# A change to a kernel

A Trainium2 kernel in raw Bass. Each change is traced through the code before it is run; then its result is given, and at the end why.

## The inputs

From the reference program:

~~~python
D_MODEL = 1024
BATCH = 1
SEQ = 512
DEPTH = 2
CHUNK = 64
N_A = DEPTH // 2
N_B = DEPTH - N_A
CONV_WIDTH = 3
N_HEADS = 16
HEAD_DIM = D_MODEL // N_HEADS
D_FF = -(-8 * D_MODEL // (3 * 256)) * 256
Q_BLOCK = 128
N_MOD = 6
LN_EPS = 1e-5
DEEPNORM_ALPHA = (2.0 * DEPTH) ** 0.25
DEEPNORM_BETA = (8.0 * DEPTH) ** -0.25
DEPTH_2 = 1
MLA_HEADS = 4
QK_NOPE = 128
QK_ROPE = 64
V_HEAD = 128
Q_LORA = 256
KV_LORA = 256
QK_HEAD = QK_NOPE + QK_ROPE
MLA_WIDTH = MLA_HEADS * V_HEAD
HG_HEADS = 4
HG_DK = 128
HG_DV = 128
HG_FDIM = HG_HEADS * HG_DK
HG_WIDTH = HG_HEADS * HG_DV
D_MIX = MLA_WIDTH + HG_WIDTH
D_FF_2 = -(-8 * D_MODEL // (3 * 256)) * 256
PLE_DIM = 256
ROPE_THETA = 10000.0
EPS = 1e-6
IN_SIZES = (Q_LORA, KV_LORA, QK_ROPE, HG_FDIM, HG_FDIM, HG_FDIM, HG_WIDTH, HG_WIDTH)
D_IN = sum(IN_SIZES)
IN_SPLITS = tuple(int(v) for v in np.cumsum(IN_SIZES)[:-1])
_drawn_inputs = setup_inputs
def setup_inputs(seed=0):
    out = dict(first_inputs(seed))
    for name, value in second_inputs(seed + 1).items():
        if name != "x":
            out[name + "_2"] = value
    return out
def setup_inputs(seed=0):
    import zlib
    import numpy as np
    out = dict(_drawn_inputs(seed))
    spreads = {}
    factors = {'b_ada': 3.555,
     'b_ada_kv': 8.0,
     'w_k': 3.313,
     'w_f': 8.0,
     'b_f': 4.729,
     'attn_w_q': 3.316,
     'g_qa_2': 8.0,
     'g_kva_2': 8.0,
     'g_qn_2': 8.0,
     'g_kn_2': 8.0,
     'lb_param_2': 64.0,
     'g_ple_2': 200.0,
     'g_hgo_2': 8.0,
     'g_ffn_2': 7.414,
     'p_2': 3.195,
     'w_ple_gate_2': 4.554,
     'w_ple_proj_2': 3.2}
    for name, (base, spread) in spreads.items():
        noise = np.random.default_rng([zlib.crc32(name.encode()), seed]).standard_normal(out[name].shape)
        drawn = base * np.exp(spread * noise) if base else spread * noise
        out[name] = __import__('jax').numpy.asarray(drawn.astype(out[name].dtype))
    for name, factor in factors.items():
        out[name] = (out[name] * factor).astype(out[name].dtype)
    return out
~~~

## The kernel

This version passes the check below. Parts that the changes do not touch are left out, as marked.

~~~python
from contextlib import ExitStack
from itertools import zip_longest
import numpy as np
import concourse.bass as bass
from concourse import mybir
F32 = mybir.dt.float32
F32R = mybir.dt.float32r
I32 = mybir.dt.int32
ALU = mybir.AluOpType
ACT = mybir.ActivationFunctionType
P = 128
S = 512
D = 1024
DT = D // P
# ... lines 15 to 18 left out
FOX_HEADS, FOX_DIM = 16, 64
MLA_HEADS, NOPE, ROPE = 4, 128, 64
QK_HEAD = NOPE + ROPE
HG_HEADS, CHUNK = 4, 64
NCH = S // CHUNK
MASKED = -1e30
COL = 256
# ... lines 26 to 29 left out
C_IDENT, C_ONES, C_MEAN, C_MASK, C_TRIF, C_TRIB, C_ROT, C_RESET, C_FREQ, C_HALF = 0, 128, 256, 384, 512, 576, 640, 768, 1280, 1281
# ... lines 31 to 67 left out
    def mark(self, signal, *event):
        signal.n += signal.by
        if self.counting:
            self.table[event] = (signal, signal.n)
        return signal.sem, signal.by
# ... lines 73 to 76 left out
    def due(self, seen, *events):
        if self.counting:
            return []
        need = {}
        for event in events:
            if event is not None:
                s, n = self.table[event]
                if n > max(seen.get(s, 0), need.get(s, 0)):
                    need[s] = n
        seen.update(need)
        return [(s.sem, n) for s, n in need.items()]
# ... lines 88 to 99 left out
def program(nc, t, out):
    with ExitStack() as ctx:
        marks = Marks()
        mark, due = marks.mark, marks.due
        signal = lambda name, by=1: marks.counter(ctx.enter_context(nc.semaphore(name)), by)
# ... lines 105 to 114 left out
        bank_full, turned_full, sums_full = signal("bank_full"), signal("turned_full"), signal("sums_full")
        scores_full, values_full = signal("scores_full"), signal("values_full")
        hi_cut, act_moved, act_curve = signal("hi_cut"), signal("act_moved"), signal("act_curve")
        act_operand, act_state = signal("act_operand"), signal("act_state")
        lo_cut, dve_bank, dve_stream = signal("lo_cut"), signal("dve_bank"), signal("dve_stream")
        dve_small, dve_operand, dve_mods = signal("dve_small"), signal("dve_operand"), signal("dve_mods")
# ... lines 121 to 138 left out
        X = tiles(x_home, DT)
        oh, off = at("operand_hi", DT * S, F32R)
        ol = at("operand_lo", DT * S, F32R)[0]
        H_hi, H_lo = tiles(oh, DT), tiles(ol, DT)
        a_home = at("operand_scratch", 2 * DT * S, F32, off)[0]
        A = tiles(a_home, 2 * DT)
# ... lines 145 to 150 left out
        E = tiles(e_home, 22)
# ... lines 152 to 157 left out
        vecs = at("vectors", 256, F32)[0]
        mods = at("modulations", 14 * DT, F32)[0]
        cols, off = at("columns", 256, F32)
        norm_w = at("norm_weights", 4 * DT, F32R, off + 160 * 4)[0][:, :].rearrange("p (k c) -> p k c", c=4)
        c_act = at("c_act", 8, F32)[0]
        diag = at("diagonals", TT * P, F32)[0]
        stat = at("stats", 256, F32)[0]
        lows = at("lower_bounds", 64, F32)[0]
        decay = at("decay", 64, F32)[0]
        B = [ctx.enter_context(nc.psum_tensor(f"bank{i}", [P, S], F32)) for i in range(8)]
        ident, ones, mean_w = (cst[:, c:c + P] for c in (C_IDENT, C_ONES, C_MEAN))
# ... lines 169 to 205 left out
        plan, place_of, where = [], [], {}
# ... lines 207 to 230 left out
        for c0 in span(0, D):
# ... lines 232 to 243 left out
        def put_heads(name, w, first, second):
            n, src = MLA_HEADS * (first + second), w.rearrange("(k p) (h n) -> k p h n", p=P, h=MLA_HEADS)
            pieces = []
# ... lines 247 to 256 left out
        for name, c0 in (("z_fb", Z0 + 2 * 512), ("z_g", Z0 + 4 * 512)):
# ... lines 258 to 263 left out
        CQ, CKV = where["mla_q"][0], where["mla_kv"][0]
        bank_line, four = [], 0
        fox_first, fox_last = where["fox_k"][1], where["fox_v"][-1]
        mla_first, mla_last = where["z_q"][1], where["z_g"][-1]
# ... lines 268 to 282 left out
        def emptied(pos):
# ... lines 284 to 298 left out
        x_total, x_squares = E[12], E[17]
        sq_ring = E[20:22]
        full_ring = E[13:16]
        gate_ring, prod_ring = E[12:16], E[16:20]
        u_ring, conv_ring = E[18:20], E[16:18]
        LN_NAME = ("ln1_g", "ln1_b", 0), ("ln2_g", "ln2_b", 0), ("ln1_g", "ln1_b", DT), ("ln2_g", "ln2_b", DT)
        summed = lambda n: DT if n < 3 else SUMMED
        LN_STREAM = (("conv_out", 1), ("ffn0_down1", 2), ("fox_o", 1), ("ffn1_down1", 2))
        NORM_FIRST = tuple((where[a][0], where[b][n]) for a, b, n in (("ffn0_gate0", "ffn0_up0", 0), ("fox_q", "fox_q", 1),
# ... lines 308 to 314 stand in the diff
                   (("w_ada", 1, 4), ("w_ada", 1, 3)))
        Q, K = G[0:8], G[12:20]
        FOX_PAIRS = FOX_HEADS // 2
        v_nat = [g_home[:, n * S:n * S + D] for n in (8, 10, 20, 22)]
        O_hi, O_lo = G_hi[0:8], G_lo[0:8]
        fox_probs = lambda hh, i: E[4 * hh + i][:, 0:(i + 1) * P]
        fox_fb = lambda p, hh: E[8 + 2 * (p % 2) + hh]
        fox_probt = lambda hh: E[12 + 4 * hh:16 + 4 * hh]
        probt_view = lambda hh: view(e_home, 12 + 4 * hh, TT, S)
        minus_f, pair_raw = E[20], E[0]
# ... lines 325 to 342 left out
        def lin(n):
            FOX.extend(u for _, u in zip(range(n), units))
# ... lines 345 to 382 left out
        UNITS = MLA_HEADS // 2 * TT
# ... lines 384 to 393 left out
        class Scan:
            def __init__(self, way, tiles_, even, odd, n):
                self.way, self.fwd, self.n = way, way == 0, n
                self.kk, self.bs, self.eq, self.ek, self.el, self.am = tiles_
                self.even, self.odd = even, odd
                self.gates = ff if self.fwd else fbw
                self.decay, self.total = decay[:, 16 * n:16 * n + 8], decay[:, 16 * n + 8:16 * n + 16]
                self.last = CHUNK - 1 if self.fwd else 0
                self.mid = CHUNK // 2 - 1 if self.fwd else CHUNK // 2
# ... lines 403 to 416 stand in the diff
        z_units = [("lin", i, b, k) for i in range(mla_first, mla_last + 1) for b in range(2) for k in range(DT)]
        MIXER, units = [], iter(z_units)
        def lin(n):
            MIXER.extend(u for _, u in zip(range(n), units))
        back = {h: [("rec", stage, 1, h) for stage in REC + NORM] for h in range(HG_HEADS)}
        LAG = 6
        def back_slot(n):
            for h in reversed(range(HG_HEADS)):
                if 0 <= n - LAG * h < len(back[h]):
                    MIXER.append(back[h][n - LAG * h])
        slot = 0
# ... lines 428 to 435 stand in the diff
                        MIXER.append(piece)
                elif early:
# ... lines 438 to 443 stand in the diff
        for piece in (("turn", UNITS - 1, 0), ("turn", UNITS - 1, 1), ("values", UNITS - 1), ("out", UNITS - 1)):
            MIXER.append(piece)
            back_slot(slot)
            slot += 1
        mix_units = iter([("mix", c, b, k) for k in range(DT - 2) for c in range(2) for b in range(2)])
        while slot < LAG * (HG_HEADS - 1) + len(back[0]):
            back_slot(slot)
            slot += 1
# ... lines 452 to 455 left out
        def sync_program(e):
            seen = {}
            loaded = {"w": 0, "mod": 0}
            def load_w(i):
                if i >= N or i < loaded["w"]:
                    return
                loaded["w"] += 1
                if i >= 3:
                    for s in due(seen, ("hi", i - 3), ("lo", i - 3)):
                        e.wait_ge(*s)
                for dst, src in plan[i][3]:
                    e.dma_start(dst(w_raw[i % 3]), src).then_inc(*mark(w_landed[i % 3], "w", i))
# ... lines 468 to 499 left out
            for i in range(3):
                load_w(i)
            load_mod(FIRST_STEPS)
            for i in range(N):
                if i == where["z_cq"][0]:
                    for s in due(seen, ("rms_low", 0, DT - 1)):
                        e.wait_ge(*s)
                    e.dma_start(pos_i, t["positions_2"].to_broadcast((P, S))).then_inc(*mark(pos_landed, "pos"))
                    for s in due(seen, ("x_normed", DT - 1), ("rms_full", 0, DT - 1), ("rms_sq", 0, DT - 1)):
# ... lines 509 to 515 stand in the diff
                    for s in due(seen, ("rms_low", 1, DT - 1)):
                        e.wait_ge(*s)
                    e.dma_start(view(e_home, 0, TT, 2 * P), t["p_2"].rearrange("l a (i p) d -> p (l a i) d", p=P)).then_inc(
                        *mark(p_landed, "p"))
                load_w(i + 3)
                if i == where["z_ff"][0]:
                    for s in due(seen, ("keys_moved",)):
                        e.wait_ge(*s)
                    e.dma_start(key_scales.rearrange("h (i p) -> (h i) p", p=P), diag[0:HT, 0:P]).then_inc(*mark(keys_stored, "keys_stored"))
# ... lines 525 to 544 left out
        def tensor_program(e):
            seen = {}
            def mod_sum(seg):
# ... lines 548 to 551 left out
                ins.then_inc(*mark(sums_full, "mod_sum", seg))
# ... lines 553 to 556 left out
            def product(i, hi, lo, hi_of, lo_of, start=True, stop=True, order=None, before=(), tiles_of=None):
                _, kt, n, _ = plan[i]
                wh, wl, pos = w_tile(i, False), w_tile(i, True), place_of[i]
                order = list(order or range(kt))
                for k in order:
                    for b in range(n // P):
                        bank, c = bank_at(pos + b)[:, :], slice(b * P, (b + 1) * P)
                        first, last = start and k == order[0], k == order[-1]
                        for s in due(seen, ("hi", i), hi_of(k), emptied(pos + b) if first else None,
                                     *(before if first else ())):
                            e.wait_ge(*s)
                        e.matmul(bank, wh[:, k, c], hi[k], start=first, stop=False)
                        for s in due(seen, ("lo", i)):
                            e.wait_ge(*s)
                        e.matmul(bank, wl[:, k, c], hi[k], start=False, stop=False)
                        for s in due(seen, lo_of(k)):
                            e.wait_ge(*s)
                        ins = e.matmul(bank, wh[:, k, c], lo[k], start=False, stop=stop and last)
                        if last and stop:
                            ins.then_inc(*mark(bank_full, "full", pos + b))
                        elif last and b == n // P - 1:
                            ins.then_inc(*mark(bank_full, "half", i))
                        elif tiles_of is not None and b == n // P - 1:
                            ins.then_inc(*mark(tile_used, "tile_used", tiles_of, k))
                if tiles_of is not None:
                    marks.table[("tile_used", tiles_of, DT - 1)] = marks.table[("full", pos + n // P - 1)]
                if stop:
                    marks.table[("used", i)] = marks.table[("full", pos + n // P - 1)]
                else:
                    marks.table[("used", i)] = marks.table[("half", i)]
            def product_tokens(i, hi_of, lo_of):
                wh, wl, pos = w_tile(i, False), w_tile(i, True), place_of[i]
# ... lines 589 to 600 left out
            def column_sums(ap, rows_, first, last, bank, c0=0, clear=True):
                for i in range(TT):
                    ins = e.matmul(bank[:, c0 + i:c0 + i + 1], ap[0:rows_, i * P:(i + 1) * P],
                                   cst[0:rows_, C_ONES:C_ONES + 1], start=first and i == 0 and clear, stop=last,
                                   skip_group_check=True)
# ... lines 606 to 610 left out
            def ln_mean(n):
                for s in due(seen, ("ln_pair", n), ("normed", n - 1, DT - 1) if n in (1, 3) else None, ("dev_moved", n - 1) if n else None):
                    e.wait_ge(*s)
                e.matmul(B[4][:, :], mean_w, x_total, start=True, stop=True).then_inc(*mark(sums_full, "ln_mean", n))
            def ln_sums(n):
                parts = [(x_total, x_squares, ("total", n, summed(n) - 1), ("sq_added", n, summed(n) - 1))]
# ... lines 617 to 623 stand in the diff
                    for s in due(seen, x2_ready):
                        e.wait_ge(*s)
                    ins = column_sums(x2, P, i == 0, last, B[5], c0=TT, clear=False)
                ins.then_inc(*mark(sums_full, "ln_sums", n))
            def ln_spread(n):
# ... lines 629 to 657 stand in the diff
                    h = c % parts
                    _, kt, _, _ = plan[i]
                    k0 = h * kt
                    product(i, hi[k0:], lo[k0:], lambda k: hi_of(k0 + k), lambda k: lo_of(k0 + k), h == 0, h == parts - 1, order)
                    if c == 2 * parts - 1 and n_ln is not None:
                        ln_mean(n_ln)
            def ffn(name, n_ln, hi_of, lo_of, norm=None):
                for part in range(2):
                    for j, g, u in ffn_chunks(name, part)[0]:
                        if norm is not None and part == 0 and j == 0:
# ... lines 668 to 701 left out
            for k in range(DT):
                wh, wl = (w[:, k * P:(k + 1) * P] for w in (fgate_hi, fgate_lo))
# ... lines 704 to 710 left out
            ins.then_inc(*mark(sums_full, "forget_in"))
# ... lines 712 to 716 left out
            def fox_scores(p, x):
                start = 0
                for i in FOX_TILES[x]:
                    n = (i + 1) * P
                    for hh in range(2):
# ... lines 722 to 724 left out
                        e.matmul(score_bank[hh][:, start:start + n], Q[p][r, i * P:(i + 1) * P], K[p][r, 0:n], start=start == 0, stop=False,
                                 skip_group_check=True)
# ... lines 727 to 761 left out
            def fox_unit(i, b, ks):
                name, pos = plan[i][0], place_of[i] + b
                wh, wl = w_tile(i, False), w_tile(i, True)
                for k in ks:
# ... lines 766 to 775 left out
                    else:
                        bank, c = bank_at(pos)[:, :], slice(b * P, (b + 1) * P)
                        hi, lo = (O_hi, O_lo) if name == "fox_o" else (H_hi, H_lo)
# ... lines 779 to 803 left out
            for d in range(DT):
# ... lines 805 to 807 left out
                ins.then_inc(*mark(sums_full, "rms_sums", 0, d))
            marks.table[("rms_sums", 0)] = marks.table[("rms_sums", 0, DT - 1)]
            def rms_spread(n):
                for s in due(seen, ("diag", "rms", n), (("normed", 3, DT - 1), ("emptied", place_of[where["mix_o"][1]]), ("rms_full", 1, DT - 1))[n]):
                    e.wait_ge(*s)
                spread(B[4], diag).then_inc(*mark(sums_full, "spread", "rms", n))
# ... lines 814 to 819 left out
            def turn_by(x, bank, event, *before):
                for s in due(seen, *before):
                    e.wait_ge(*s)
                e.matmul(bank[:, :], cst[:, C_ROT:C_ROT + P], x, start=True, stop=True).then_inc(*mark(sums_full, *event))
            def latent_sums(half):
# ... lines 825 to 828 left out
                ins.then_inc(*mark(sums_full, "lat_sums", half))
            def latent_spread(half):
                for s in due(seen, ("diag", "lat", half), ("lat_used", 1) if half else ("rms_full", 0, DT - 1)):
                    e.wait_ge(*s)
                spread(B[4], diag).then_inc(*mark(sums_full, "spread", "lat", half))
# ... lines 834 to 844 left out
            column_sums(sq_ring[0], ROPE, True, True, B[5]).then_inc(*mark(sums_full, "kr_sums"))
# ... lines 846 to 848 left out
            def mla_project(n):
                src, x0 = (CQ, 0) if n < 6 else (CKV, 2)
                pos, c = proj_pos(n), (n if n < 6 else n - 6) * P
                wh, wl = w_tile(src, False)[:, :, c:c + P], w_tile(src, True)[:, :, c:c + P]
# ... lines 853 to 859 left out
            def mla_values_in(ti):
                pos, c = place_of[CKV] + TT + ti, slice(ti * P, (ti + 1) * P)
                wh, wl = (w_tile(CKV, x)[:, :, MLA_HEADS * NOPE:] for x in (False, True))
# ... lines 863 to 869 left out
            def mla_norm(n):
# ... lines 871 to 874 left out
                for i in range(TT):
                    sums, picked = (B[6][:, c + i:c + i + TT + 1:TT], cst[:, C_HALF:C_HALF + 2]) if kind == "r" else (B[6][:, c + i:c + i + 1], ones_col)
                    ins = e.matmul(sums, sq_ring[n % 2][:, i * P:(i + 1) * P], picked, start=n == 0 and i == 0, stop=kind != "q",
                                   skip_group_check=True)
                ins.then_inc(*mark(sums_full, "mla_sums", n))
# ... lines 880 to 899 left out
            e.transpose(B[6][0:HT, P:2 * P], mla_r[:, HT:2 * HT], ident).then_inc(*mark(turned_full, "keys_turned"))
# ... lines 901 to 928 left out
            def z_unit(i, b, k):
                pos, c = place_of[i] + b, slice(b * P, (b + 1) * P)
                wh, wl = w_tile(i, False), w_tile(i, True)
# ... lines 932 to 942 left out
            def mix_unit(c, b, k):
                i = where["mix_o"][c]
                bank, cc = bank_at(place_of[i] + b)[:, :], slice(b * P, (b + 1) * P)
                wh, wl = w_tile(i, False), w_tile(i, True)
# ... lines 947 to 953 left out
            def rec_pairs(sc, h):
# ... lines 955 to 964 left out
                for i in range(TT):
                    ins = e.transpose(sc.odd[:, i * P:(i + 1) * P], sc.el[:, i * P:(i + 1) * P], ident)
                ins.then_inc(*mark(turned_full, "rec_turned", w, h))
            def rec_old(sc, h):
                if sc.fwd:
                    return [("fwd_moved", h - 1), ("rec_chain", 0, h - 1)] if h else [("keys_moved",), ("mods", len(SEGS) - 1)]
# ... lines 971 to 978 stand in the diff
                    r = slice(CHUNK * (n % 2), CHUNK * (n % 2) + CHUNK)
                    for s in due(seen, ("rec_kt", w, h), ("hv",), ("rec_am", w, h)):
                        e.wait_ge(*s)
                    e.matmul(sc.bank(n), sc.kk[r, n // 2 * P:(n // 2 + 1) * P], v2[r, n // 2, h * P:(h + 1) * P],
                             start=True, stop=True).then_inc(*mark(values_full, "rec_kv", w, h, n))
            def rec_output(sc, h):
                w = sc.way
                for i in range(TT):
                    c = slice(i * P, (i + 1) * P)
                    for s in due(seen, ("rec_chain", w, h), ("rec_am", w, h), ("rec_eb", w, h)):
# ... lines 989 to 994 left out
                ins.then_inc(*mark(values_full, "rec_out", w, h))
            def rec_finish(n, h):
                sc = scan_of(1, h)
                if n == "norm_sums":
                    for s in due(seen, ("rec_sq", h), ("rec_added", h)):
                        e.wait_ge(*s)
                    column_sums(sc.ek, P, True, True, sc.odd).then_inc(*mark(sums_full, "rec_sums", h))
                if n == "spread":
                    for s in due(seen, ("rec_diag", h), ("rec_var", h)):
                        e.wait_ge(*s)
                    spread(sc.odd, hq[h]).then_inc(*mark(sums_full, "rec_spread", h))
# ... lines 1006 to 1030 left out
            def stream_sums(n):
# ... lines 1032 to 1036 left out
                ins.then_inc(*mark(sums_full, "rms_sums", n))
# ... lines 1038 to 1075 left out
        def scalar_program(e):
            seen = {}
            cuts = [0]
            def cut(i):
                if i >= N or i < cuts[0]:
                    return
                cuts[0] += 1
                n = plan[i][1] * plan[i][2]
                for s in due(seen, ("w", i), ("used", i - 2) if i >= 2 else None, ("lo", i - 2) if i >= 2 else None):
                    e.wait_ge(*s)
                e.activation(w_hi[i % 2][:, 0:n], w_raw[i % 3][:, 0:n], ACT.Copy).then_inc(*mark(hi_cut, "hi", i))
# ... lines 1087 to 1089 left out
            def empty(pos, dst, func, event, *before, scale=1.0):
                for s in due(seen, ("full", pos), *before):
                    e.wait_ge(*s)
                e.activation(dst, bank_at(pos)[:, :], func, scale=scale).then_inc(*mark(act_moved, *event))
                marks.table[("emptied", pos)] = marks.table[event]
            def split(dst, src, event, *before):
                for s in due(seen, *before):
                    e.wait_ge(*s)
                e.activation(dst, src, ACT.Copy).then_inc(*mark(act_operand, *event))
            def operand_hi(event, d, a, b, *before):
                for s in due(seen, *before):
                    e.wait_ge(*s)
                e.activation(H_hi[d], X[d], ACT.Identity, scale=a[:, d:d + 1], bias=b[:, d:d + 1]).then_inc(
# ... lines 1103 to 1109 left out
            def ln_gather(n, d):
                if d == 2:
                    e.preload_act_table_set("sqrt_and_others")
                    if n < 3:
                        for s in due(seen, ("ln_cols", n)):
                            e.wait_ge(*s)
                        e.activation(norm_w[:, :, 0:2], cols[:, 6 * n * DT:(6 * n + 2) * DT].rearrange("p (c k) -> p k c", c=2), ACT.Copy).then_inc(
                            *mark(act_operand, "norm_w_hi", n))
                for i in range(0 if d == 2 else d, d + 1) if d >= 2 else ():
                    dst = x_squares if i == 0 else sq_ring[(i - 1) % 2]
                    square(dst, X[i], ("sq", n, i), ("shifted", n, i), sq_free(n, i))
                    if n < 3:
                        for s in due(seen, ("shifted", n, i), ("ln_cols", n), ("used", LAST_USE[n])):
                            e.wait_ge(*s)
                        e.activation(H_hi[i], X[i], ACT.Identity, scale=col_at(n, 0)[:, i:i + 1]).then_inc(*mark(act_operand, "raw", n, i))
            def ln_root(n):
                for s in due(seen, ("ln_var", n)):
                    e.wait_ge(*s)
                e.activation(stat[:, TT:2 * TT], stat[:, 0:TT], ACT.Sqrt).then_inc(*mark(act_curve, "ln_root", n))
# ... lines 1129 to 1166 left out
            for d in range(DT):
                for s in due(seen, ("x_turned", d)):
                    e.wait_ge(*s)
                e.activation(X[d], B[d % 4][:, :], ACT.Copy).then_inc(*mark(act_moved, "x_moved", d))
# ... lines 1171 to 1174 left out
            for j in range(DT // 2):
                i = where["conv_c"][j]
                take(i)
                for b in range(2):
                    empty(place_of[i] + b, gate_ring[(2 * j + b) % 4], ACT.Copy, ("conv_gate", 2 * j + b),
                          ("conv_u", 2 * j + b - 4) if j >= 2 else ("hlo", "conv", DT - 1))
                take(where["conv_v"][j])
                take(where["conv_b"][j])
                for b in range(2):
                    d = 2 * j + b
# ... lines 1185 to 1192 stand in the diff
                for d in range(DT):
                    operand_hi(("h", "ln", n), d, col_at(n, 0), col_at(n, 1), ("normed", n, d), ("ln_cols", n), ("tile_used", n, d))
                    if d == 2 and gates is not None:
                        for b in range(2):
# ... lines 1197 to 1202 stand in the diff
            for s in due(seen, ("wf_clear",)):
                e.wait_ge(*s)
            e.dma_start(wf_home[:, :, 0:FOX_HEADS], t["w_f"].rearrange("(k p) n -> p k n", p=P)).then_inc(*mark(wf_landed, "wf"))
            for s in due(seen, ("mods", len(SEGS) - 1)):
                e.wait_ge(*s)
            e.dma_start(pair_raw[:, 0:PAIR_COLS], t["constants"][:, C_COLS:C_COLS + PAIR_COLS]).then_inc(*mark(pair_landed, "pair_raw"))
            for j, i in enumerate(where["fox_q"]):
                if j == 2:
                    for s in due(seen, ("wf",), ("ln_sums", 1)):
                        e.wait_ge(*s)
                    e.activation(fgate_hi[:, :], wf_flat, ACT.Copy).then_inc(*mark(act_operand, "fgate_hi"))
# ... lines 1214 to 1230 left out
            e.activation(pair_r[:, :], pair_raw[:, 0:PAIR_COLS], ACT.Copy).then_inc(*mark(act_operand, "pair_masks"))
            def fox_key(j, b):
                empty(place_of[where["fox_k"][j]] + b, K[2 * j + b], ACT.Copy, ("k_moved", 2 * j + b))
            def fox_value_in(j, ti):
# ... lines 1235 to 1237 left out
                e.activation(v_nat[ti][:, j * COL:(j + 1) * COL], bank_at(pos)[:, 0:COL], ACT.Copy).then_inc(*mark(act_moved, "emptied", pos))
# ... lines 1239 to 1253 left out
            def fox_move(p, x):
# ... lines 1255 to 1265 left out
                ins.then_inc(*mark(act_moved, "fox_pt", p, x, 0))
            for step in FOX:
# ... lines 1268 to 1284 left out
                elif step[0] == "values":
# ... lines 1286 to 1288 left out
                    e.activation(O_hi[p], value_bank(p)[:, :], ACT.Copy).then_inc(*mark(act_operand, "fox_o_hi", p))
# ... lines 1290 to 1295 left out
            def rms_root(n, event):
                for s in due(seen, ("rms_var", n)):
                    e.wait_ge(*s)
                e.activation(stat[:, TT:2 * TT], stat[:, 0:TT], ACT.Sqrt).then_inc(*mark(act_curve, event, n))
# ... lines 1300 to 1321 left out
            def latent_root(half):
                for s in due(seen, ("lat_var", half)):
                    e.wait_ge(*s)
                e.activation(stat[:, TT:2 * TT], stat[:, 0:TT], ACT.Sqrt).then_inc(*mark(act_curve, "lat_root", half))
# ... lines 1326 to 1344 left out
            def value_in(j):
                i = where["z_v"][j]
                take(i)
                for ti in range(TT):
# ... lines 1349 to 1351 left out
                    e.activation(v2[:, ti, j * COL:(j + 1) * COL], bank_at(pos)[:, 0:COL], ACT.Copy).then_inc(
# ... lines 1353 to 1406 left out
            def z_out(i, b):
# ... lines 1408 to 1412 left out
                else:
# ... lines 1414 to 1416 left out
                    e.activation(dst[n], dst[n], func).then_inc(*mark(act_moved, event, n))
# ... lines 1418 to 1426 left out
            for step in MIXER:
# ... lines 1428 to 1437 left out
                elif step[0] == "turn" and step[2] == 0:
# ... lines 1439 to 1441 left out
                    e.activation(mla_pt(0), B[4][:, :], ACT.Copy).then_inc(*mark(act_moved, "mla_pt", u, 0))
                elif step[0] == "out":
# ... lines 1444 to 1446 left out
                    e.activation(pair_cols(gh, u), B[5][:, 0:2 * P].rearrange("p (h n) -> p h n", h=2), ACT.Copy).then_inc(
                        *mark(act_operand, "mla_hi", u))
                elif step[0] == "rec":
# ... lines 1450 to 1455 left out
                    elif stage == "mask":
                        for s in due(seen, ("rec_turned", way, h), ("rec_el", way, h)):
                            e.wait_ge(*s)
                        e.activation(sc.kk, sc.odd[:, :], ACT.Copy).then_inc(*mark(act_state, "rec_kt", way, h))
                    elif stage == "added" and sc.fwd:
                        for s in due(seen, ("rec_out", 0, h)):
                            e.wait_ge(*s)
                        e.activation(ff[h], sc.even[:, :], ACT.Copy).then_inc(*mark(act_moved, "fwd_moved", h))
# ... lines 1464 to 1473 left out
            for k in range(2):
                for s in due(seen, ("p_turned", k), ("rms_sums", 2)):
                    e.wait_ge(*s)
                e.activation(full_ring[k], B[6 + k][:, :], ACT.Copy).then_inc(*mark(act_moved, "p_moved", k))
# ... lines 1478 to 1490 left out
            for i in range(TT):
                for s in due(seen, ("o_turned", i, 1), ("used", where["ffn2_down1"][-1])):
                    e.wait_ge(*s)
                e.activation(o_nat[:, i, S:2 * S], B[(2 * i + 1) % 4][:, :], ACT.Copy).then_inc(*mark(act_moved, "o", i, 1))
        def vector_program(e):
            seen = {}
            cuts = [0]
            def cut(i):
                if i >= N or i < cuts[0]:
                    return
                cuts[0] += 1
                n = plan[i][1] * plan[i][2]
                for s in due(seen, ("w", i), ("hi", i), ("used", i - 2) if i >= 2 else None):
                    e.wait_ge(*s)
                e.tensor_tensor(w_lo[i % 2][:, 0:n], w_raw[i % 3][:, 0:n], w_hi[i % 2][:, 0:n].bitcast(F32), ALU.subtract).then_inc(
                    *mark(lo_cut, "lo", i))
            def mod_add(seg):
# ... lines 1508 to 1511 left out
                e.tensor_tensor(mods[:, seg * DT:(seg + 1) * DT], B[7][:, 0:DT], vecs[:, c:c + DT], ALU.add).then_inc(
# ... lines 1513 to 1533 left out
            def small(dst, event, emit_ready, a, s1, op0, s2=None, op1=None):
                for s in due(seen, *emit_ready):
                    e.wait_ge(*s)
                if op1 is None:
                    e.tensor_scalar(dst, a, s1, None, op0).then_inc(*mark(dve_small, *event))
                else:
                    e.tensor_scalar(dst, a, s1, s2, op0, op1).then_inc(*mark(dve_small, *event))
            def pair(dst, event, ready, a, b, op):
                for s in due(seen, *ready):
                    e.wait_ge(*s)
                e.tensor_tensor(dst, a, b, op).then_inc(*mark(dve_small, *event))
# ... lines 1545 to 1559 left out
            def operand_lo(event, d, tag, ring=full_ring, *before):
                for s in due(seen, ("h", *tag, d), ("operand", *tag, d), *before):
                    e.wait_ge(*s)
                e.tensor_tensor(H_lo[d], ring[d % 3], H_hi[d].bitcast(F32), ALU.subtract).then_inc(*mark(dve_operand, *event, d))
            def diagonals(dst, r, event, *ready):
# ... lines 1565 to 1568 left out
                ins.then_inc(*mark(dve_small, *event))
# ... lines 1570 to 1574 left out
            def ln_gather(n, d):
                name = LN_STREAM[n][0]
                if d == 1:
                    for s in due(seen, ("x_added", name, 0), ("x_added", name, 1)):
                        e.wait_ge(*s)
                    e.tensor_tensor(x_total, X[0], X[1], ALU.add).then_inc(*mark(dve_stream, "ln_pair", n))
                for i in range(0 if d == 2 else d, d + 1) if d >= 2 else ():
                    for s in due(seen, ("ln_mean", n), ("x_added", name, i), ("ln_pair", n)):
                        e.wait_ge(*s)
                    e.scalar_tensor_tensor(out=X[i], in0=B[4][:, :], scalar=-D / (2.0 * P), in1=X[i], op0=ALU.mult, op1=ALU.add).then_inc(
                        *mark(dve_stream, "shifted", n, i))
                if d == 2 and n < 3:
                    for s in due(seen, ("norm_w_hi", n)):
                        e.wait_ge(*s)
                    e.tensor_tensor(norm_w[:, :, 2:4], cols[:, 6 * n * DT:(6 * n + 2) * DT].rearrange("p (c k) -> p k c", c=2),
                                    norm_w[:, :, 0:2].bitcast(F32), ALU.subtract).then_inc(*mark(dve_operand, "norm_w", n))
                for i in range(0 if d == 3 else d - 1, d + 1) if d >= 3 and d % 2 and n < 3 else ():
                    for s in due(seen, ("raw", n, i), ("used", LAST_USE[n])):
                        e.wait_ge(*s)
# ... lines 1594 to 1608 stand in the diff
                    e.wait_ge(*s)
                e.tensor_tensor(dst, bank_at(pos)[:, :], inv_dev, ALU.mult).then_inc(*mark(dve_bank, "emptied", pos))
                for s in due(seen, ("emptied", pos), ("mean_dev", n), ("norm_sum", n, x)):
                    e.wait_ge(*s)
                e.scalar_tensor_tensor(out=dst, in0=mean_dev, scalar=norm_a(x, b), in1=dst, op0=ALU.mult, op1=ALU.add).then_inc(
                    *mark(dve_stream, *event))
            def norm_gates(n, name):
                norm_moved(n, 0)
# ... lines 1617 to 1634 left out
            def normalise(n):
# ... lines 1636 to 1641 left out
                def centre(d):
                    for s in due(seen, ("ln_sums", n), ("shifted", n, d)):
                        e.wait_ge(*s)
                    e.tensor_tensor(X[d], X[d], B[6][:, :], ALU.subtract).then_inc(*mark(dve_stream, "centred", n, d))
# ... lines 1646 to 1648 left out
                e.reciprocal(r, r).then_inc(*mark(dve_small, "ln_r", n))
# ... lines 1650 to 1658 left out
                for d in range(DT):
                    for s in due(seen, ("spread", "ln", n), ("centred", n, d)):
                        e.wait_ge(*s)
                    e.tensor_tensor(X[d], X[d], B[4][:, :], ALU.mult).then_inc(*mark(dve_stream, "normed", n, d))
                    if d + 3 < DT:
                        centre(d + 3)
                    if d > 0 and n < 3:
                        operand_lo(("hlo", "ln", n), d - 1, ("ln", n), ln_full, ("tile_used", n, d - 1))
                    if d == 2 and n < 3:
                        if n == 1:
                            norm_queries(n, 0)
                        else:
# ... lines 1671 to 1676 stand in the diff
                        norm_ups(n, f"ffn{n // 2}")
            def residual(name, parts, gate=None, gate_event=None, n_ln=None, x_ready=None):
                for c, i in enumerate(where[name]):
                    take(i)
                    if c == 0 and n_ln is not None and n_ln < 3:
                        ln_columns(n_ln)
                    if c % parts == parts - 1:
                        for b in range(2):
                            d, pos = 2 * (c // parts) + b, place_of[i] + b
                            for s in due(seen, ("full", pos), gate_event, x_ready(d) if x_ready else None):
# ... lines 1687 to 1720 left out
            for b in rowbuf:
                e.memset(b[:, 0:P], 0.0).then_inc(*mark(dve_small, "cleared"))
# ... lines 1723 to 1726 left out
            e.tensor_copy(vecs[:, :], B[6][:, 0:2 * P]).then_inc(*mark(dve_small, "vecs"))
# ... lines 1728 to 1809 left out
            def fox_divide(p, x):
# ... lines 1811 to 1813 left out
                e.reciprocal(stat[:, c:c + n], stat[:, c:c + n]).then_inc(*mark(dve_small, "fox_rs", p, x))
# ... lines 1815 to 1833 left out
            for step in FOX:
# ... lines 1835 to 1849 left out
                else:
# ... lines 1851 to 1853 left out
                    e.tensor_tensor(O_lo[p], value_bank(p)[:, :], O_hi[p].bitcast(F32), ALU.subtract).then_inc(*mark(dve_operand, "fox_o_lo", p))
# ... lines 1855 to 1858 left out
            def rms_root(n):
# ... lines 1860 to 1863 left out
                e.reciprocal(r, r).then_inc(*mark(dve_small, "rms_r", n))
                diagonals(diag, r, ("diag", "rms", n), ("rms_r", n), ("keys_stored",) if n == 1 else None)
            def rms_operand(n, gain, x_ready):
                for d in range(DT + 1):
# ... lines 1868 to 1873 left out
                    if d % 2 == 0 and d > 0:
                        for s in due(seen, ("h", "rms", n, d - 1), ("rms_full", n, d - 1)):
                            e.wait_ge(*s)
                        e.tensor_tensor(H_lo[d - 1], full_ring[(d - 1) % 3], H_hi[d - 1].bitcast(F32), ALU.subtract).then_inc(
# ... lines 1878 to 1917 left out
            e.reciprocal(lsum, lsum).then_inc(*mark(dve_small, "l_inv"))
            pair(low, ("l_low",), [("l_inv",)], le0, lsum, ALU.mult)
            small(oml, ("lower",), [("l_low",)], low, -1.0, ALU.mult, 1.0, ALU.add)
            def latent_root(half):
# ... lines 1922 to 1925 left out
                e.reciprocal(r, r).then_inc(*mark(dve_small, "lat_r", half))
# ... lines 1927 to 1955 left out
            e.tensor_copy(kr_ss, B[5][:, 0:TT]).then_inc(*mark(dve_small, "kr_used"))
# ... lines 1957 to 1980 left out
            e.tensor_copy(diag[0:HT, 0:P], B[6][0:HT, P:2 * P]).then_inc(*mark(dve_small, "keys_moved"))
# ... lines 1982 to 1988 left out
            def rec_sums(sc, h):
# ... lines 1990 to 2028 left out
            def rec_chain(sc, h, k):
# ... lines 2030 to 2055 left out
            def mla_max(u):
# ... lines 2057 to 2066 left out
            def mla_divide(u):
# ... lines 2068 to 2070 left out
                e.reciprocal(mla_rs[:, c], mla_rs[:, c]).then_inc(*mark(dve_small, "mla_rs", u))
# ... lines 2072 to 2267 left out
        for part in (sync_program, tensor_program, scalar_program, vector_program, gpsimd_program):
# ... lines 2269 to 2305 left out
~~~

## The check

Each version is built for the chip and then run in the instruction-level simulator with its race detector on. The run must end, and the outputs must be finite and agree with the reference within bounds. A version can fail by a data race, a semaphore race, a deadlock, NaN or inf, wrong values, a read of memory that it has not written, or a refusal by the build. The simulator fills memory that was never written with NaN and refuses most reads of bytes that still belong to an earlier tile.

## Change 1, to the kernel above

~~~diff
--- before.py
+++ after.py
@@ -308,7 +308,7 @@
                                                                       ("ffn1_gate0", "ffn1_up0", 0)))
         LAST_USE = (where["conv_b"][-1], where["ffn0_up1"][-1], where["fox_v"][-1])
         inv_dev, mean_dev, ln_full = G[10], G[11], G[21:24]
-        norm_raw, norm_sum = stat[:, 216:232], stat[:, 232:240]
+        norm_sum, norm_rows = stat[:, 232:240], E[18][0:4, :]
         norm_a = lambda x, b: norm_sum[:, 4 * x + 2 * b:4 * x + 2 * b + 1]
         norm_b = lambda x, b: norm_sum[:, 4 * x + 2 * b + 1:4 * x + 2 * b + 2]
         LN_SEGS = ((("w_ada", 0, 4), ("w_ada", 0, 3)), (("w_ada", 1, 1), ("w_ada", 1, 0)),
@@ -403,14 +403,14 @@
                 self.order = list(range(NCH)) if self.fwd else list(range(NCH))[::-1]
                 self.tri = C_TRIF if self.fwd else C_TRIB
             def before(self, h):
-                return ((0, h - 1) if h else None) if self.fwd else (None, None, (0, HG_HEADS - 1), (1, 0))[h]
+                return ((0, h - 1) if h else None) if self.fwd else ((0, HG_HEADS - 1), None, None, (1, 0))[h]
             def state(self, h, n):
                 return (self.gates[h] if n < 4 else self.el)[:, n % 4 * P:(n % 4 + 1) * P]
             def bank(self, n):
                 return (self.even, self.odd)[n % 2][:, n // 2 * P:(n // 2 + 1) * P]
         forward = Scan(0, X[0:6], B[6], B[7], 0)
-        backward = [Scan(1, home, B[6 * (h % 2)], B[6 * (h % 2) + 1], 1 + h % 3)
-                    for h, home in enumerate((A[0:6], A[6:12], X[0:6], A[0:6]))]
+        backward = [Scan(1, home, B[6 * (1 - h % 2)], B[6 * (1 - h % 2) + 1], 1 + h % 3)
+                    for h, home in enumerate((X[0:6], A[0:6], A[6:12], X[0:6]))]
         scan_of = lambda way, h: backward[h] if way else forward
         REC = ("logs", "sums", "exps", "operands", "pairs", "mask", "states", "chain", "outputs", "added")
         NORM = ("squares", "norm_sums", "var", "root", "diag", "spread", "scaled", "rounded")
@@ -428,8 +428,8 @@
         for u in range(UNITS):
             early = u < UNITS // 2
             rec = iter([("rec", stage, 0, u) for stage in REC])
-            pieces = (("scores", u), 4, 4, ("turn", u - 1, 0), ("exp", u), 4, ("turn", u - 1, 1), 4, ("divide", u), ("values", u - 1), 4,
-                      ("out", u - 1), 4)
+            pieces = (("scores", u), 3, 3, ("turn", u - 1, 0), ("exp", u), 2, ("turn", u - 1, 1), 3, ("divide", u), ("values", u - 1), 2,
+                      ("out", u - 1), 3)
             for piece in pieces:
                 if isinstance(piece, tuple):
                     if piece[1] >= 0:
@@ -438,6 +438,7 @@
                     lin(piece)
                     MIXER.extend(r for _, r in zip(range(2 if piece is pieces[-1] else 1), rec))
                 else:
+                    lin(6 if slot < 5 else 2)
                     back_slot(slot)
                     slot += 1
             MIXER.extend(rec if early else ())
@@ -509,7 +510,8 @@
                         e.wait_ge(*s)
                     e.dma_start(stream_spill, x_home[:, :]).then_inc(*mark(spill_stored, "spilled"))
                 if i == where["mix_o"][0]:
-                    for s in due(seen, ("spilled",), ("rec_out", 1, 2), ("rec_sums", 2), ("mla_max", UNITS - 1)):
+                    load_w(i + 3)
+                    for s in due(seen, ("spilled",), ("rec_out", 1, 3), ("rec_sums", 3), ("mla_max", UNITS - 1)):
                         e.wait_ge(*s)
                     e.dma_start(x_home[:, :], stream_spill).then_inc(*mark(spill_loaded, "x_back"))
                 if i == where["ffn2_gate0"][0]:
@@ -617,7 +619,7 @@
                 parts += [(X[d], sq_ring[(d - 1) % 2], ("shifted", n, d), ("sq", n, d)) for d in range(summed(n), DT)]
                 for i, (x, x2, x_ready, x2_ready) in enumerate(parts):
                     last = i == len(parts) - 1
-                    for s in due(seen, x_ready, (("vecs",), ("centred", 0, DT - 1), ("fox_o_lo", FOX_PAIRS - 1), ("centred", 2, DT - 1))[n]):
+                    for s in due(seen, x_ready, ("norm_sum", n - 1, 1) if n else None, (("vecs",), ("centred", 0, DT - 1), ("fox_o_lo", FOX_PAIRS - 1), ("centred", 2, DT - 1))[n]):
                         e.wait_ge(*s)
                     e.matmul(B[6][:, :], mean_w, x, start=i == 0, stop=last)
                     column_sums(x, P, i == 0, last, B[5])
@@ -629,29 +631,38 @@
                 for s in due(seen, ("diag", "ln", n), ("shifted", n, DT - 1)):
                     e.wait_ge(*s)
                 spread(B[4], diag).then_inc(*mark(sums_full, "spread", "ln", n))
-            def norm_columns(n, x):
+            def norm_rows_of(n, x):
                 i = NORM_FIRST[n][x]
                 wh, wl = w_tile(i, False), w_tile(i, True)
+                for s in due(seen, ("hi", i), ("lo", i), ("norm_w", n), ("norm_rows", n, 0) if x else ("norm_rows", n - 1, 1) if n else None):
+                    e.wait_ge(*s)
+                for k in range(DT):
+                    e.matmul(B[7][0:4, COL:2 * COL], norm_w[:, k, :], wh[:, k, :], start=k == 0, stop=False, skip_group_check=True)
+                    ins = e.matmul(B[7][0:2, COL:2 * COL], norm_w[:, k, 0:2], wl[:, k, :], start=False, stop=k == DT - 1, skip_group_check=True)
+                ins.then_inc(*mark(sums_full, "norm_rows_in", n, x))
+            def norm_columns(n, x):
+                for s in due(seen, ("norm_rows", n, x), ("norm_sum", n, 0) if x else ("norm_sum", n - 1, 1) if n else None, ("diag", "ln", n)):
+                    e.wait_ge(*s)
                 for b in range(2):
-                    c, c0 = slice(b * P, (b + 1) * P), 16 + 8 * x + 4 * b
-                    for s in due(seen, ("hi", i), ("lo", i), ("norm_w", n), ("norm_moved", n - 1, x) if n else None):
-                        e.wait_ge(*s)
-                    for k in range(DT):
-                        e.matmul(B[7][:, c0:c0 + 4], wh[:, k, c], norm_w[:, k, :], start=k == 0, stop=False, skip_group_check=True)
-                        ins = e.matmul(B[7][:, c0:c0 + 2], wl[:, k, c], norm_w[:, k, 0:2], start=False, stop=k == DT - 1, skip_group_check=True)
+                    c0 = 16 + 4 * x + 2 * b
+                    for part in range(2):
+                        ins = e.matmul(B[5][:, c0:c0 + 2], norm_rows[:, x * COL + b * P:x * COL + (b + 1) * P], ident[0:4, 2 * part:2 * part + 2],
+                                       start=part == 0, stop=part == 1, skip_group_check=True)
                 ins.then_inc(*mark(sums_full, "norm_columns", n, x))
             def norm_products(n):
                 i, u = NORM_FIRST[n]
                 raw, raw_lo = (lambda k: ("raw", n, k)), (lambda k: ("raw_lo", n, k))
                 take(i)
-                norm_columns(n, 0)
+                norm_rows_of(n, 0)
                 product(i, H_hi, H_lo, raw, raw_lo, stop=False, order=range(DT - 1))
                 ln_sums(n)
                 product(i, H_hi, H_lo, raw, raw_lo, start=False, order=[DT - 1])
                 take(u)
+                norm_rows_of(n, 1)
+                ln_spread(n)
+                norm_columns(n, 0)
+                product(u, H_hi, H_lo, raw, raw_lo, tiles_of=n)
                 norm_columns(n, 1)
-                ln_spread(n)
-                product(u, H_hi, H_lo, raw, raw_lo, tiles_of=n)
             def residual(name, parts, hi, lo, hi_of, lo_of, n_ln=None, order=None):
                 for c, i in enumerate(where[name]):
                     take(i)
@@ -971,8 +982,8 @@
                 if h >= 2:
                     return [("rec_added", h - 2), ("rec_scaled", h - 2)]
                 if h:
-                    return [("fwd_moved", HG_HEADS - 1), ("rec_chain", 0, HG_HEADS - 1)]
-                return [("emptied", place_of[mla_last]), ("emptied", place_of[mla_last] + 1)]
+                    return [("emptied", place_of[mla_last]), ("emptied", place_of[mla_last] + 1)]
+                return [("fwd_moved", HG_HEADS - 1), ("rec_chain", 0, HG_HEADS - 1)]
             def rec_states(sc, h):
                 w = sc.way
                 for n in range(NCH):
@@ -1185,8 +1196,14 @@
                     split(G_hi[d], conv_ring[d % 2], ("ghi", "conv", d), ("conv_y", d))
             residual("conv_out", 1, 0)
             def ln_operand(n, gates=None):
+                def rows_moved(x):
+                    for s in due(seen, ("norm_rows_in", n, x)):
+                        e.wait_ge(*s)
+                    e.activation(norm_rows[:, x * COL:(x + 1) * COL], B[7][0:4, COL:2 * COL], ACT.Copy).then_inc(*mark(act_moved, "norm_rows", n, x))
+                rows_moved(0)
                 ln_root(n)
                 cut(NORM_FIRST[n][1] + 1)
+                rows_moved(1)
                 for s in due(seen, ("spread", "ln", n)):
                     e.wait_ge(*s)
                 e.activation(inv_dev, B[4][:, :], ACT.Copy).then_inc(*mark(act_moved, "dev_moved", n))
@@ -1197,6 +1214,7 @@
                             for s in due(seen, ("gate_in", gates, b)):
                                 e.wait_ge(*s)
                             e.activation(gate_ring[b], gate_ring[b], ACT.Silu, bias=norm_b(0, b)).then_inc(*mark(act_curve, "gate", gates, b))
+                cut(NORM_FIRST[n][1] + 2)
             ln_operand(0, "ffn0")
             ffn("ffn0", 1, norm=0)
             ln_operand(1)
@@ -1594,15 +1612,9 @@
                     e.scalar_tensor_tensor(out=H_lo[i], in0=X[i], scalar=col_at(n, 0)[:, i:i + 1], in1=H_hi[i].bitcast(F32), op0=ALU.mult,
                                            op1=ALU.subtract).then_inc(*mark(dve_operand, "raw_lo", n, i))
             def norm_moved(n, x):
-                c = slice(8 * x, 8 * x + 8)
                 for s in due(seen, ("norm_columns", n, x)):
                     e.wait_ge(*s)
-                e.tensor_copy(norm_raw[:, c], B[7][:, 16 + 8 * x:24 + 8 * x]).then_inc(*mark(dve_small, "norm_moved", n, x))
-                for s in due(seen, ("norm_moved", n, x)):
-                    e.wait_ge(*s)
-                parts = norm_raw[:, c].rearrange("p (b c) -> p b c", c=4)
-                e.tensor_tensor(norm_sum[:, 4 * x:4 * x + 4].rearrange("p (b c) -> p b c", c=2), parts[:, :, 0:2], parts[:, :, 2:4], ALU.add).then_inc(
-                    *mark(dve_small, "norm_sum", n, x))
+                e.tensor_copy(norm_sum[:, 4 * x:4 * x + 4], B[5][:, 16 + 4 * x:20 + 4 * x]).then_inc(*mark(dve_small, "norm_sum", n, x))
             def norm_out(n, x, b, dst, event):
                 pos = place_of[NORM_FIRST[n][x]] + b
                 for s in due(seen, ("full", pos), ("dev_moved", n), ("ln_sums", n)):
@@ -1671,6 +1683,7 @@
                             norm_gates(n, f"ffn{n // 2}")
                 if n < 3:
                     operand_lo(("hlo", "ln", n), DT - 1, ("ln", n), ln_full, ("tile_used", n, DT - 1))
+                    cut(NORM_FIRST[n][1] + 2)
                     if n == 1:
                         norm_queries(n, 1)
                     else:
~~~

### Trace

1. Hunks in order.
- `norm_raw` goes. `norm_rows` becomes `E[18][0:4, :]`.
- Backward heads 0..3 move to X[0:6], A[0:6], A[6:12], X[0:6]. Even heads use B[6]/B[7], odd heads B[0]/B[1]. `before` is rotated.
- `lin` counts shrink, and late slots gain `lin(6 if slot < 5 else 2)`.
- Sync calls `load_w(i + 3)` earlier at `mix_o[0]`, and the restore waits on head 3.
- `ln_sums` waits on `norm_sum(n-1, 1)`.
- `norm_rows_of` writes B[7][0:4, 256:512]. `norm_columns` writes B[5] columns 16..23. `norm_products` is reordered.
- `rec_old` swaps heads 0 and 1.
- ACT gains `rows_moved` and `cut(u+2)`.
- DVE `norm_moved` becomes one copy from B[5]; DVE gains `cut(u+2)`.

2. Arithmetic of the norm columns. For each k the stationary operand `norm_w[:, k, :]` is 128x4 and the moving operand `wh[:, k, :]` is 128x256, giving rows (a_hi, b_hi, a_lo, b_lo). The second matmul adds `wl` times the two hi columns into rows 0 and 1. Then `norm_rows[:, 128 columns]` (K=4) against `ident[0:4, 0:2]` yields rows 0,1 as columns; part 1 with `ident[0:4, 2:4]` adds rows 2,3. That is the old sum of parts. Columns: x=0,b=0 gives 16,17; x=0,b=1 gives 18,19; x=1 gives 20..23. The copy takes 16+4x to 20+4x into `norm_sum[4x:4x+4]`, matching `norm_a` and `norm_b`. Values agree.

3. Does a start flag destroy a live sum? In `norm_rows_of`, start in B[7] occurs only at k=0; the Trainium skill's PSUM page says it clears bits over the bank and written quadrants. Rows 0..3 lie in one quadrant, and the two-row matmul adds to set bits. In B[5], each b starts its own pair after the preceding pair is complete; bits are cleared, not data. The statistics sums in columns 0..7 are finished because `norm_columns` waits on `("diag", "ln", n)`. All four written ranges keep their values.

4. B[7] ordering. PE writes row set 0 and increments `norm_rows_in(n,0)`; ACT waits on it and reads B[7]; PE waits `norm_rows(n,0)` before row set 1. `norm_columns(n,1)` waits for `norm_rows(n,1)`, so PE work after it follows the ACT read. Could a modulation sum inside `take(u)` collide with ACT's first read? The body of `take` is left out. The old DVE read of x=0 came at d==2, behind DVE's wait for the spread, which PE issued after `take(u)`; ACT's first read waits only on `norm_rows_in(n,0)`, so this window is new.

5. B[5] ordering. x=1 waits on `("norm_sum", n, 0)`, so DVE has read x=0. The next statistics group waits on `("norm_sum", n - 1, 1)`. For n=1 the forget-gate bank is not printed; DVE performs `norm_moved` before the `emptied` mark of fox_q[1]'s banks, so a user placed after the later fox_q products is behind it through bank reuse.

6. E[18] contents. It is also `u_ring[0]` and `prod_ring[2]`, and part of `fox_probt(1)`. At n=0, `norm_w` follows `shifted`, which follows `x_added` of conv_out, whose product consumed every conv tile. At n=1 the same holds through ffn0's down product, at n=2 through fox_o. The next write of `prod_ring[2]` serves the second chunk, whose `full` mark is made by PE after `norm_columns(n,1)`. ACT's write precedes the read under `norm_rows(n,x)`. The overlap closes. Where `wf_home` lies is not printed.

7. Does `norm_w` get overwritten early? ACT writes it for n+1 after its own `rows_moved(1)` for n, which waited on `norm_rows_in(n,1)`, the last reader. Closed.

8. Could the new waits form a cycle? PE: rows 0, product i, sums, product i, rows 1, spread, columns 0, product u, columns 1. ACT: rows 0, root, cut(u+1), rows 1, wait spread. cut(u+1) needs `used(u-1)`, the product of i, which precedes PE's rows 1. Spread needs the diagonal from DVE, which needs ACT's root; that comes before rows 1. Columns 1 needs `norm_sum(n,0)`, made by DVE after d==2; the `tile_used` it meets on the way comes from product u, already issued. No cycle.

9. `cut(u+2)` needs `used(u)`, raised by product u before columns 1. On ACT it follows the d loop; on DVE it follows the last `operand_lo` and needs ACT's hi. ACT's loop needs only `normed`, `tile_used` and `gate_in`, all earlier on DVE. `cut` must be called in sequence: ACT prints u+1 first. The corresponding DVE call lies in left-out lines and is not judged. The slot `w_hi[u%2]` is reused only after product u; the moved columns read no weights.

10. Mixer counts. Old early pieces gave 6*4=24 per unit, 96 over four units. New ones give 3+3+2+3+2+3=16, so 64. Late slots 0..4 add 30 and slot 5 adds 2: 96 again. Head 1 starts at `LAG` 6, thus in slot 6 after those units. Does head 0 at slot 0 need operand memory still read by z products? It sits in X, so A is untouched. Its gate tiles fall in `z_fb`, ahead of `z_g`, the last printed z group; ordering of the first tiles is left out.

11. Scan ownership. Head 0 follows forward head 3 in X and B[6]/B[7]: `before` gives (0,3) and `rec_old` waits `fwd_moved 3` and `rec_chain 0 3`. Head 1 takes B[0]/B[1] after both `emptied` events of `mla_last`. Heads 2 and 3 wait on h-2, the same bank parity. Head 3 reuses X and decay slot 1 with `before` (1,0); 18 slots separate their starts, equal to the 18 stages. Who guards A[0:6] for head 1 against z reads? The consuming lines of `before` are left out; the old heads 0 and 1 both returned None on A, as heads 1 and 2 do now.

12. Restore of X. Last X user is head 3; sync waits `rec_out(1,3)`, `rec_sums 3`, `mla_max`. `load_w(mix_o[0]+3)` before it waits only for hi/lo of mix_o[0], whose cut needs a z tile used, so no dependence on the restore exists. The second call returns by `i < loaded["w"]`. B[0]/B[1] after head 3: later output tiles follow the products that finish mix_o[0] and mix_o[1] on PE, whose last k needs head 3's finished result.

13. Operands: ACT reads PSUM from partition 0 in fp32; the K=4 matmul has both operands at partition 0 in SBUF as fp32, while B[7] gets F32R operands with 256 moving columns. Nothing printed is illegal.

14. Nothing printed fails. The riskiest new access is the ACT write and PE read of `norm_rows` in borrowed E[18], closed by the `("norm_rows", n, x)` wait and by `full` of the next chunk. Residual doubt lies in head 1's unseen guard on A and DVE's cut sequence. The forecast is a pass.

Verdict before the run: it passes the check (chance of passing: 77 in 100).

### Result

The version passed the check. It also gave the right result on a Trainium2 chip.

## Why change 1 passed

A near version failed with a data race:

~~~text
PsumBankConflict: PSUM bank conflict (core 0): Activation READ(bank7) and the earlier PE WRITE(bank7) both use PSUM bank 7, partitions 0-31, and nothing orders them: the earlier instruction is PE instruction #948 and engine Activation is only synchronized with PE instructions through #940.
Prior Instruction I-1847 :  PE Matmult out=[dt.float32@bank7_set+18:[[512, 128], [1, 2]]] in=[dt.float32@constants_71_set+2:[[1283, 4], [1, 2]], dt.float32@scratch_63_set+9344:[[11264, 4], [1, 128]]] start_tensor_calc=False stop_tensor_calc=True tile_size=(32, 128) tile_position=(0, 0)  update:S[sums_full]++1
[cut]
~~~

From that version to this one:

~~~diff
--- before.py
+++ after.py
@@ -620,5 +620,5 @@
                 for i, (x, x2, x_ready, x2_ready) in enumerate(parts):
                     last = i == len(parts) - 1
-                    for s in due(seen, x_ready, (("vecs",), ("centred", 0, DT - 1), ("fox_o_lo", FOX_PAIRS - 1), ("centred", 2, DT - 1))[n]):
+                    for s in due(seen, x_ready, ("norm_sum", n - 1, 1) if n else None, (("vecs",), ("centred", 0, DT - 1), ("fox_o_lo", FOX_PAIRS - 1), ("centred", 2, DT - 1))[n]):
                         e.wait_ge(*s)
                     e.matmul(B[6][:, :], mean_w, x, start=i == 0, stop=last)
@@ -642,10 +642,10 @@
                 ins.then_inc(*mark(sums_full, "norm_rows_in", n, x))
             def norm_columns(n, x):
-                for s in due(seen, ("norm_rows", n, x), ("norm_sum", n - 1, x) if n else None):
+                for s in due(seen, ("norm_rows", n, x), ("norm_sum", n, 0) if x else ("norm_sum", n - 1, 1) if n else None, ("diag", "ln", n)):
                     e.wait_ge(*s)
                 for b in range(2):
                     c0 = 16 + 4 * x + 2 * b
                     for part in range(2):
-                        ins = e.matmul(B[7][:, c0:c0 + 2], norm_rows[:, x * COL + b * P:x * COL + (b + 1) * P], ident[0:4, 2 * part:2 * part + 2],
+                        ins = e.matmul(B[5][:, c0:c0 + 2], norm_rows[:, x * COL + b * P:x * COL + (b + 1) * P], ident[0:4, 2 * part:2 * part + 2],
                                        start=part == 0, stop=part == 1, skip_group_check=True)
                 ins.then_inc(*mark(sums_full, "norm_columns", n, x))
@@ -1615,5 +1615,5 @@
                 for s in due(seen, ("norm_columns", n, x)):
                     e.wait_ge(*s)
-                e.tensor_copy(norm_sum[:, 4 * x:4 * x + 4], B[7][:, 16 + 4 * x:20 + 4 * x]).then_inc(*mark(dve_small, "norm_sum", n, x))
+                e.tensor_copy(norm_sum[:, 4 * x:4 * x + 4], B[5][:, 16 + 4 * x:20 + 4 * x]).then_inc(*mark(dve_small, "norm_sum", n, x))
             def norm_out(n, x, b, dst, event):
                 pos = place_of[NORM_FIRST[n][x]] + b
~~~

The easiest place to break is the overlap between PE's column matmuls and ACT's second row copy. PE issues `norm_rows_of(n, 1)`, `ln_spread(n)`, `norm_columns(n, 0)`. ACT's `rows_moved(1)` waits only on `("norm_rows_in", n, 1)` and reads `B[7][0:4, COL:2 * COL]`, so it can run beside the column matmuls.

The near version wrote those columns to `B[7][:, c0:c0 + 2]`. Its message names a PE write at bank7+18, input scratch+9344 and constants+2. 9344 is 18*512+128, so x=0, b=1, part=1: the last matmul of `norm_columns(n, 0)`. PE #940 is likely the end of `norm_rows_of(n, 1)`: four spread matmuls and four column matmuls then reach #948. The ACT read is likely `rows_moved(1)`. Its columns differ from the write's, but the message and the Trainium skill's PSUM page both go by bank and partition quadrant.

This version writes `B[5][:, c0:c0 + 2]`, so that pair shares no bank. B[5] brings its own readers: `("diag", "ln", n)` puts the columns behind DVE's use of the statistics, `("norm_sum", n, 0)` puts x=1 behind the copy of x=0, and `("norm_sum", n - 1, 1)` in `ln_sums` holds the next group.

The trace in hindsight. The forecast was right. Steps 3 to 5 carry it: they order the B[5] accesses by `diag` and `norm_sum`, and the B[7] row handover by `norm_rows`. One detail of step 9 is wrong: `tile_used` is raised by PE's `product`, not by DVE, and the list of ACT's waits leaves out `ln_cols`. Its conclusion stands, because product u is issued before columns 1. The trace never set ACT's read of row set 1 against `norm_columns(n, 0)`, the pair that broke the near version; its step 1 records the separate banks without drawing that conclusion. Steps 4, 5, 6, 9, 10 and 11 left doubts on unprinted lines: the body of `take`, the forget-gate bank, the place of `wf_home`, DVE's cut sequence, the ordering of the first z tiles and the users of `before`. The pass settles these for the simulator, and the chip run gave the right result. The recount of step 10 holds: 64 + 30 + 2 = 96.

To carry over. When small matmul results are placed beside a staging area in one PSUM bank, check each other engine's read of that bank against the matmuls issued after the event it waits on, by bank and quadrant, even where the columns are disjoint.
